# A change to a kernel

A Trainium2 kernel in raw Bass. Each change is traced through the code before it is run; then its result is given, and at the end why.

## The inputs

From the reference program:

~~~python
D_MODEL = 1024
BATCH = 1
SEQ = 256
DEPTH = 2
CONV_DIM = 512
CONV_WIDTH = 31
SB_HEADS = 8
SB_HEAD_DIM = 64
SB_DIM = SB_HEADS * SB_HEAD_DIM
SB_BLOCK = 128
GLA_HEADS = 4
GLA_DK = 128
GLA_DV = 128
GLA_KDIM = GLA_HEADS * GLA_DK
GLA_VDIM = GLA_HEADS * GLA_DV
GLA_GATE_RANK = 16
GLA_GATE_TAU = 16.0
GLA_CHUNK = 64
N_BRANCH = 3
IN_SIZES = (2 * CONV_DIM, 3 * SB_DIM, GLA_KDIM, GLA_KDIM, GLA_VDIM, GLA_VDIM, GLA_GATE_RANK, N_BRANCH * D_MODEL)
IN_COLS = 2 * CONV_DIM + 3 * SB_DIM + 2 * GLA_KDIM + 2 * GLA_VDIM + GLA_GATE_RANK + N_BRANCH * D_MODEL
D_FF = 2816
N_EXPERTS = 8
TOP_K = 2
D_FF_EXPERT = 3584
N_ADA = 6
EPS = 1e-6
kernel_name = 'hybrid_gated_conv_stickbreak_gla_moe'
_drawn_inputs = setup_inputs
def setup_inputs(seed: int = 0) -> dict:
    key = jax.random.key(seed)
    ks = iter(jax.random.split(key, 40))
    def nrm(shape, scale):
        return jax.random.normal(next(ks), shape, jnp.float32) * scale
    def gain(shape):
        return 1.0 + nrm(shape, 0.02)
    L = DEPTH
    ND = (DEPTH + 1) // 2
    NM = DEPTH // 2
    return {
        'x': nrm((BATCH, SEQ, D_MODEL), 1.0),
        'c': nrm((BATCH, D_MODEL), 1.0),
        'ada_w': nrm((L, D_MODEL, N_ADA * D_MODEL), 0.5 * D_MODEL ** -0.5),
        'ada_b': nrm((L, N_ADA * D_MODEL), 0.02),
        'mix_pre_g': gain((L, D_MODEL)),
        'mix_post_g': gain((L, D_MODEL)),
        'ffn_pre_g': gain((L, D_MODEL)),
        'ffn_post_g': gain((L, D_MODEL)),
        'w_in': nrm((L, D_MODEL, IN_COLS), D_MODEL ** -0.5),
        'gla_a2': nrm((L, GLA_GATE_RANK, GLA_KDIM), GLA_GATE_RANK ** -0.5),
        'gla_a_b': nrm((L, GLA_KDIM), 0.02),
        'conv_dw': nrm((L, CONV_WIDTH, CONV_DIM), CONV_WIDTH ** -0.5),
        'conv_dw_b': nrm((L, CONV_DIM), 0.02),
        'conv_ln_g': gain((L, CONV_DIM)),
        'conv_ln_b': nrm((L, CONV_DIM), 0.02),
        'gla_norm_g': gain((L, GLA_VDIM)),
        'w_conv_out': nrm((L, CONV_DIM, D_MODEL), CONV_DIM ** -0.5),
        'w_sb_out': nrm((L, SB_DIM, D_MODEL), SB_DIM ** -0.5),
        'w_gla_out': nrm((L, GLA_VDIM, D_MODEL), GLA_VDIM ** -0.5),
        'w_o': nrm((L, D_MODEL, D_MODEL), D_MODEL ** -0.5),
        'ffn_w_gate': nrm((ND, D_MODEL, D_FF), D_MODEL ** -0.5),
        'ffn_w_up': nrm((ND, D_MODEL, D_FF), D_MODEL ** -0.5),
        'ffn_w_down': nrm((ND, D_FF, D_MODEL), D_FF ** -0.5),
        'router_w': nrm((NM, D_MODEL, N_EXPERTS), D_MODEL ** -0.5),
        'moe_w_gate': nrm((NM, N_EXPERTS, D_MODEL, D_FF_EXPERT), D_MODEL ** -0.5),
        'moe_w_up': nrm((NM, N_EXPERTS, D_MODEL, D_FF_EXPERT), D_MODEL ** -0.5),
        'moe_w_down': nrm((NM, N_EXPERTS, D_FF_EXPERT, D_MODEL), D_FF_EXPERT ** -0.5),
    }
def setup_inputs(seed=0):
    import zlib
    import numpy as np
    out = dict(_drawn_inputs(seed))
    spreads = {}
    factors = {'mix_post_g': 2.83,
     'ffn_post_g': 4.062,
     'gla_a_b': 8.0,
     'conv_dw_b': 4.358,
     'conv_ln_g': 3.386,
     'gla_norm_g': 8.0}
    for name, (base, spread) in spreads.items():
        noise = np.random.default_rng([zlib.crc32(name.encode()), seed]).standard_normal(out[name].shape)
        drawn = base * np.exp(spread * noise) if base else spread * noise
        out[name] = __import__('jax').numpy.asarray(drawn.astype(out[name].dtype))
    for name, factor in factors.items():
        out[name] = (out[name] * factor).astype(out[name].dtype)
    return out
~~~

## The kernel

This version passes the check below. Parts that the changes do not touch are left out, as marked.

~~~python
from contextlib import ExitStack
import concourse.bass as bass
import numpy as np
from concourse import mybir
F32 = mybir.dt.float32
F32R = mybir.dt.float32r
BF16 = mybir.dt.bfloat16
I32 = mybir.dt.int32
U32 = mybir.dt.uint32
ALU = mybir.AluOpType
ACT = mybir.ActivationFunctionType
P = 128
D = 1024
T = 256
DEPTH = 2
KC = D // P
# ... lines 17 to 22 left out
D_FF = 2816
N_EXP = 8
# ... lines 25 to 37 left out
PAIRS = D_FF // 256
# ... lines 39 to 50 left out
def plan():
    units = [("ada", 0, 0, k) for k in range(KC)]
    for layer in range(DEPTH):
        later = [("ada", 0, g, k) for g in (1, 2) for k in range(KC)] if layer == 0 else []
        for u in range(Z_UNITS + G_UNITS):
            units.append(("z", layer, u, 0))
            if later and (u < 9 or u % 2):
                units.append(later.pop(0))
        units += [("out", layer, b, h) for b in (1, 0, 2) for h in range(2)]
        units += [("wo", layer, q, 0) for q in range(4)]
        if layer == 0:
# ... lines 62 to 69 stand in the diff
    return units
PLAN = plan()
N_UNITS = len(PLAN)
W_UNITS = [u for u in PLAN if u[0] != "ada"]
N_W = len(W_UNITS)
POS = {u: n for n, u in enumerate(PLAN)}
WPOS = {u: n for n, u in enumerate(W_UNITS)}
# ... lines 77 to 82 left out
def slots():
    slot, freed, last = {}, {}, [-1] * 4
# ... lines 85 to 97 left out
        last[slot[u]] = w
# ... lines 99 to 113 left out
A_GATES = A_H + 2048
A_Y = A_GATES + 6144
YW = TAPS - 1 + T
A_SQ = A_Y + 4 * YW
A_SK = A_SQ + 1024
A_SV = A_SK + 1024
A_GQ = A_SV + 1024
# ... lines 121 to 125 left out
C_ID, C_ONES, C_LNEG, C_NEG = (A_CONST + P * i for i in range(4))
# ... lines 127 to 133 left out
def program(nc, x_t, vecs, c_row, glr_w, a2, router, stream, experts, out_t):
    with ExitStack() as ctx:
        def sb(name, shape, dt=F32):
            return ctx.enter_context(nc.sbuf_tensor(name, shape, dt))
        def sem(name):
            return ctx.enter_context(nc.semaphore(name))
        raw = sb("raw", [P, RAW, WORDS])
        w_hi2 = sb("w_hi", [P, SPLIT, WORDS], F32R)
        w_lo2 = sb("w_lo", [P, SPLIT, WORDS], F32R)
        ar = sb("arena", [P, A_END])
        acts = sb("acts", [P, 10240 + SHIFT], F32R)
        w_hi = [w_hi2[:, 0, :], w_hi2[:, 1, :], acts[:, 4096:6144], acts[:, 6144:8192]]
        w_lo = [w_lo2[:, 0, :], w_lo2[:, 1, :], acts[:, 8192:10240], acts[:, 8192:10240]]
# ... lines 147 to 152 stand in the diff
        Z = bank[3:5]
        O = bank[5:7]
        M = bank[7]
        def area(at, *dims):
            n = int(np.prod(dims))
            v = ar[:, at:at + n]
            if len(dims) == 2:
                return v.rearrange("p (a b) -> p a b", a=dims[0])
            if len(dims) == 3:
                return v.rearrange("p (a b c) -> p a b c", a=dims[0], b=dims[1])
            return v
# ... lines 164 to 168 left out
        def f32(ap):
            return ap.bitcast(F32)
# ... lines 171 to 190 left out
        ident, ones = area(C_ID, P), area(C_ONES, P)
# ... lines 192 to 206 left out
        ff_hi = [split_area(4096 + 1024 * b, 2, T) for b in range(2)]
        ff_lo = [split_area(4096 + 1024 * b + 512, 2, T) for b in range(2)]
        silu_g = [area(A_Y, 2, T), area(A_Y + 512, 2, T)]
        prod = [area(A_SQ, 2, T), area(A_SQ + 512, 2, T)]
        def bcast(row, n):
            return row.unsqueeze(1).to_broadcast([P, n, T])
        h_tok = area(A_GATES, 2 * D)
        moe_y = area(A_GATES + 2048, KC * T)
# ... lines 215 to 229 stand in the diff
        router_sb = area(A_GQ + 256, KC, N_EXP)
        index = sb("index", [P, 2, 8], U32)
        xe_hi, xe_lo = split_area(SHIFT, KC * P), split_area(SHIFT + 1024, KC * P)
        ye_hi, ye_lo = split_area(SHIFT + 2048, D), split_area(SHIFT + 3072, D)
        sel_t = sb("selection_turned", [P, T], F32R)
        ae_hi = [split_area(SHIFT + 4096 + 1024 * b, 512) for b in range(2)]
        ae_lo = [split_area(SHIFT + 4096 + 1024 * b + 512, 512) for b in range(2)]
        merged = area(A_H, KC, T)
        def flat(buffer):
# ... lines 239 to 244 stand in the diff
        raw_taken = sem("raw_unit_taken")
        consumed = sem("unit_consumed")
# ... lines 247 to 252 left out
        dve_step, act_step, pool_step = sem("dve_step"), sem("act_step"), sem("pool_step")
        norm_squares, norm_sum, norm_root = sem("norm_squares"), sem("norm_sum"), sem("norm_root")
# ... lines 255 to 258 left out
        mask_written = sem("mask_written")
# ... lines 260 to 276 left out
        ff_split, down_done = sem("ffn_split"), sem("ffn_down_done")
# ... lines 278 to 280 left out
        htok_turned, htok_copied = sem("h_turned"), sem("h_tok_copied")
        logits_done, gap_ready, exp_done = sem("logits_done"), sem("logit_gap_ready"), sem("router_exp_done")
        routed, counted, list_ready = sem("routed"), sem("tokens_counted"), sem("overflow_list_ready")
        moe_consts = sem("moe_constants_written")
        sel_ready, sel_turned = sem("selection_ready"), sem("selection_turned")
        gathered, xe_hi_done, xe_split = sem("gathered"), sem("expert_input_high"), sem("expert_input_split")
# ... lines 287 to 290 left out
        sel_zeroed, sel_w_ready = sem("selection_zeroed"), sem("weighted_selection_ready")
# ... lines 292 to 311 left out
        def two(ap):
            return ap.rearrange("p (a b) -> p a b", a=2)
# ... lines 314 to 316 left out
        def moe_unit(step, k, rounds=0):
# ... lines 318 to 320 left out
        def over_steps(eng, body):
            eng.wait_ge(list_ready, 1)
# ... lines 323 to 330 left out
        def _(sp):
# ... lines 332 to 335 left out
            sp.dma_start(cond[0], c_row.to_broadcast([P, D])).then_inc(cond_loaded, 16)
# ... lines 337 to 356 left out
            for half in range(2):
                c = KC // 2 * half
                sp.wait_ge(x_updated, (2 * DEPTH - 1) * KC + c + KC // 2)
# ... lines 360 to 362 left out
        def _(pool):
            pool.memset(neg, -1.0).then_inc(consts, 1)
            pool.memset(ones, 1.0).then_inc(consts, 1)
            pool.memset(ar[:, C_EPS:C_EPS + 8], EPS).then_inc(consts, 1)
            pool.wait_ge(consts, 3)
            pool.affine_select(l_neg, neg, [[-1, P]], ALU.is_ge, 0.0, 0, 1).then_inc(consts, 1)
            pool.affine_select(ident, ones, [[-1, P]], ALU.is_equal, 0.0, 0, 1).then_inc(consts, 1)
            pool.memset(far_or_zero[:, :], 0.0).then_inc(mask_written, 1)
            pool.wait_ge(mask_written, 1)
# ... lines 372 to 377 stand in the diff
                    w = vec(layer, "conv_dw")[:, TAPS * 3 + k:TAPS * 3 + k + 1]
                    src, acc, product = ypad[:, 3, k:k + T], conv_acc[:, 3, :], conv_tmp[:, k % 2, :]
                    if k == 0:
                        pool.tensor_scalar(acc, src, w, vec(layer, "conv_dw_b")[:, 3:4],
                                           ALU.mult, ALU.add).then_inc(pool_taps, 1)
# ... lines 383 to 385 left out
                    pool.tensor_scalar(product, src, w, None, ALU.mult).then_inc(pool_products, 1)
# ... lines 387 to 389 left out
                    pool.tensor_tensor(acc, acc, product, ALU.add).then_inc(pool_taps, 1)
            for layer in range(DEPTH):
                if layer:
                    pool.wait_ge(ff_split, PAIRS)
# ... lines 394 to 399 left out
                both = area(A_GQ, 8, P)
                pool.affine_select(both, both, [[0, 8], [1, P]], ALU.is_ge, 0.0, 0, -1).then_inc(pool_step, 1)
                pool.wait_ge(pool_step, layer + 1)
                pool.memset(both[0:CH, :, CH:P], 0.0).then_inc(sc_masked, 1)
                for q in range(4):
# ... lines 405 to 408 left out
                    pool.tensor_tensor(m, m, gates[:, 2 * q:2 * q + 2, :], ALU.add).then_inc(branch_added, 1)
            pool.wait_ge(c_split, DEPTH)
# ... lines 411 to 417 stand in the diff
            def link(ins):
                steps[0] += 1
                ins.then_inc(act_step, 1)
                act.wait_ge(act_step, steps[0])
# ... lines 422 to 431 left out
            def norm(sums=M):
                norms[0] += 1
                act.wait_ge(norm_sum, norms[0])
                link(act.activation(rt, sums[:, 0:T], ACT.Ln, bias=eps, scale=1.0 / D))
                act.activation(rs, rt, ACT.Exp, scale=-0.5).then_inc(norm_root, 1)
# ... lines 437 to 455 left out
            def copy_unit(u, to, func=ACT.Copy, scale=1.0):
                act.wait_ge(consumed, WPOS[u] + 1)
                b = BANKS[u][0][0]
                act.activation(to, two(bank[b]), func, scale=scale).then_inc(bank_read[b], 1)
# ... lines 460 to 515 left out
            def hook(layer, i):
# ... lines 517 to 556 left out
                if i == 27:
# ... lines 558 to 564 left out
                    act.activation(rt, Z[1][:, 0:T], ACT.Copy, scale=1.0 / CONV).then_inc(mean_copied, 1)
# ... lines 566 to 587 left out
            def dense_norm():
                root_ahead()
                for q in range(4):
                    if q < 3:
                        act.wait_ge(down_done, q + 1)
# ... lines 593 to 617 left out
            for layer in range(DEPTH):
                units = mixer_units(layer)
# ... lines 620 to 630 left out
                if layer == 0:
                    for i, u in enumerate(FFN_UNITS):
# ... lines 633 to 636 left out
                        if i >= LAG:
                            b = FFN_UNITS[i - LAG]
                            if b[0] == "gate":
# ... lines 640 to 643 left out
                            mixer_norms(layer)
                else:
                    for i in (38, 39):
                        moe_hi(0, i - 38)
                        evacuate(layer, i, units[i])
# ... lines 649 to 656 stand in the diff
                act.wait_ge(consumed, moe_unit(step, k, rounds)[3] + 1)
                act.activation(silu_e[odd], bank[2 * odd][:, :], ACT.Silu).then_inc(silu_done, 1)
            def expert_step(step, expert, first=False):
                for k in range(4):
                    if k == 2:
                        expert_result(step)
                    if not (first and k < 3):
# ... lines 664 to 666 left out
                act.activation(sel_t[:, :], bank[5][:, 0:T], ACT.Sign).then_inc(sel_signed, 1)
# ... lines 668 to 681 left out
            def tile_high(step, odd, t):
                act.wait_ge(turned, step * FT + t + 1)
                act.activation(ae_hi[odd], bank[4][:, :], ACT.Copy).then_inc(ae_hi_done, 1)
            def input_high(step, half):
                act.wait_ge(gathered, step * 2 + half + 1)
                act.activation(xe_hi[:, 512 * half:512 * half + 512], (bank[7], bank[2])[half][:, :],
                               ACT.Copy).then_inc(xe_hi_done, 1)
            def expert_result(step):
                act.wait_ge(consumed, step * EU + N_W)
                for half in range(2):
                    act.activation(ye_hi[:, 512 * half:512 * half + 512], bank[5 + half][:, :],
# ... lines 693 to 698 stand in the diff
            n_steps = over_steps(act, expert_step)
            expert_result(n_steps)
            root_ahead()
            for p in range(4):
                act.wait_ge(moe_added, n_steps * 4 + p + 1)
                act.activation(area(A_SQ + 512 * p, 512), moe_y[:, 512 * p:512 * p + 512],
# ... lines 705 to 707 left out
        def _(dve):
            steps, norms = [0], [0]
            def link(ins):
                steps[0] += 1
                ins.then_inc(dve_step, 1)
                dve.wait_ge(dve_step, steps[0])
            def write_lo(u):
                w = WPOS[u]
                dve.wait_ge(hi_written, w + 1)
                dve.tensor_tensor(w_lo[SLOT[u]], raw[:, POS[u] % RAW, :], f32(w_hi[SLOT[u]]),
                                  ALU.subtract).then_inc(raw_taken, 1)
# ... lines 719 to 746 left out
            def split(hi, lo, src, done, value):
                link(dve.tensor_copy(hi, src))
                dve.tensor_tensor(lo, src, f32(hi), ALU.subtract).then_inc(done, 1)
                dve.wait_ge(done, value)
            def reciprocal_rms():
                norms[0] += 1
                dve.wait_ge(norm_root, norms[0])
            def norm_in(layer, a, count, split_too=True):
                if count > 1:
                    reciprocal_rms()
                for c in range(KC + 2):
                    if c < KC:
                        dve.scalar_tensor_tensor(hf[:, c, :], x[:, c, :], mod(layer, a)[:, c:c + 1], rs,
                                                 ALU.mult, ALU.mult).then_inc(h_scaled, 1)
                    if c >= 2 and split_too:
                        dve.wait_ge(h_ready, KC * (count - 1) + c - 1)
                        dve.tensor_tensor(h_lo[:, c - 2, :], hf[:, c - 2, :], f32(h_hi[:, c - 2, :]),
                                          ALU.subtract).then_inc(h_split, 1)
            def norm_out(src, layer, p, count, banks=None):
                reciprocal_rms()
                for c in range(KC + 1):
                    if c < KC:
                        steps[0] += 1
                        of = two(banks[c // 2])[:, c % 2, :] if banks else src[:, c, :]
                        dve.scalar_tensor_tensor(src[:, c, :], of, mod(layer, p)[:, c:c + 1], rs,
                                                 ALU.mult, ALU.mult).then_inc(dve_step, 1)
                    if c:
                        dve.wait_ge(dve_step, steps[0] - (c < KC))
                        dve.tensor_tensor(x[:, c - 1, :], x[:, c - 1, :], src[:, c - 1, :],
                                          ALU.add).then_inc(x_updated, 1)
                dve.wait_ge(x_updated, KC * count)
            def glu(layer, h):
# ... lines 779 to 783 left out
                dve.tensor_tensor(ypad[:, 2 * h:2 * h + 2, TAPS - 1:YW], two(bank[b]), sig,
                                  ALU.mult).then_inc(bank_read[b], 1)
                dve.wait_ge(bank_read[b], before + 1)
            taps_done = {}
            def taps(layer, i):
                for n in range(2):
                    for c in range(3):
                        first = (4, 4, 6)[c]
# ... lines 792 to 877 left out
            def hook(layer, i):
# ... lines 879 to 907 left out
                if i == 29:
# ... lines 909 to 911 left out
                    dve.tensor_tensor(conv_acc, conv_acc, bcast(rs, 4), ALU.mult).then_inc(cv_scaled, 1)
# ... lines 913 to 920 left out
                if i in (35, 36):
                    for q in (2 * i - 70, 2 * i - 69):
                        dve.wait_ge(merged_hi, 4 * layer + q + 1)
                        dve.tensor_tensor(h_lo[:, 2 * q:2 * q + 2, :], merged[:, 2 * q:2 * q + 2, :],
                                          f32(h_hi[:, 2 * q:2 * q + 2, :]), ALU.subtract).then_inc(s_split, 1)
# ... lines 926 to 929 left out
            def moe_lo(step, k, rounds=0):
                slot, _, s, w = moe_unit(step, k, rounds)
                dve.wait_ge(hi_written, w + 1)
                dve.tensor_tensor(expert_lo[s], raw[:, slot, :], f32(expert_hi[s]),
                                  ALU.subtract).then_inc(raw_taken, 1)
            dve.wait_ge(cond_ready, 1)
            order = iter(PLAN)
# ... lines 937 to 947 left out
            for layer in range(DEPTH):
                units = mixer_units(layer)
# ... lines 950 to 967 left out
                if layer == 0:
                    for i, u in enumerate(FFN_UNITS):
# ... lines 970 to 974 left out
                        if i >= LAG and FFN_UNITS[i - LAG][0] == "up":
                            b = FFN_UNITS[i - LAG]
                            t = b[2]
                            wait_read(dve, ("gate", 0, t, 0))
                            dve.wait_ge(consumed, WPOS[b] + 1)
                            bk, before = BANKS[b][0]
                            dve.tensor_tensor(prod[t % 2], two(bank[bk]), silu_g[t % 2],
                                              ALU.mult).then_inc(bank_read[bk], 1)
# ... lines 983 to 993 left out
            def select(column, to, w, ready):
                for t in range(2):
                    col = bass.ds(column + 16 * t, 1)
                    dve.tensor_scalar(to[:, P * t:P * t + P], iota, places_f[:, col], w[:, col],
# ... lines 998 to 1050 stand in the diff
                dve.scalar_tensor_tensor(act_e[odd], bank[2 * odd + 1][:, :], slot_w, silu_e[odd],
                                         ALU.mult, ALU.mult).then_inc(act_done, 1)
            def split_tile(step, odd, t):
                dve.wait_ge(ae_hi_done, step * FT + t + 1)
                dve.tensor_tensor(ae_lo[odd], bank[4][:, :], f32(ae_hi[odd]), ALU.subtract).then_inc(ae_split, 1)
            def split_input(step, half):
                src = (bank[7], bank[2])[half]
                c = 512 * half
                dve.wait_ge(xe_hi_done, step * 2 + half + 1)
                dve.tensor_tensor(xe_lo[:, c:c + 512], src[:, :], f32(xe_hi[:, c:c + 512]),
                                  ALU.subtract).then_inc(xe_split, 1)
            def split_result(step):
                for half in range(2):
                    c = 512 * half
                    dve.wait_ge(ye_copied, step * 2 + half + 1)
                    dve.tensor_tensor(ye_lo[:, c:c + 512], bank[5 + half][:, :], f32(ye_hi[:, c:c + 512]),
                                      ALU.subtract).then_inc(ye_split, 1)
            def add_result(step):
                for p in range(4):
                    dve.wait_ge(scattered, step * 4 + p + 1)
                    to = moe_y[:, 512 * p:512 * p + 512]
                    dve.tensor_tensor(to, to, SCATTER[p][:, :], ALU.add).then_inc(moe_added, 1)
            def expert_step(step, expert, first=False):
                for k in range(4):
                    if k == 2:
                        split_result(step)
# ... lines 1077 to 1082 stand in the diff
                    moe_lo(step, k)
                dve.wait_ge(slot_w_ready, step + 1)
                multiply(step, 3, 0, 0)
# ... lines 1086 to 1091 left out
                select(column, sel, chosen_f, sel_ready)
# ... lines 1093 to 1098 left out
            def tile(step, r, rounds, t, whole):
                for j in range(0 if whole else 2, 6):
                    moe_lo(step, 4 + 6 * r + j, rounds)
                    if j == 2:
                        split_tile(step, r, t - 1)
# ... lines 1104 to 1109 stand in the diff
            n_steps = over_steps(dve, expert_step)
            split_result(n_steps)
            add_result(n_steps)
            norm_out(area(A_GATES + 2048, KC, T), 1, P_F, 2 * DEPTH)
        @block.tensor
        def _(pe):
            norms = [0]
            pe.wait_ge(consts, 5)
            def parts(slot, hi=w_hi, lo=w_lo):
                return ((hi[slot], True), (hi[slot], False), (lo[slot], True))
            def norm_sums(first=0, last=4, squares=squares, sums=M):
                for q in range(first, last):
                    pe.wait_ge(norm_squares, 4 * norms[0] + q + 1)
                    for c in (2 * q, 2 * q + 1):
                        mm = pe.matmul(sums[:, 0:T], ones, squares[:, c, :], start=(c == 0), stop=(c == KC - 1),
                                       skip_group_check=True)
                if last == 4:
                    mm.then_inc(norm_sum, 1)
                    norms[0] += 1
# ... lines 1129 to 1161 left out
            def project_branch(u, hi, lo):
                s = begin(u)
                for c in range(4):
                    out = two(bank[BANKS[u][c // 2][0]])
                    for k in range(4):
                        for n, (w, high) in enumerate(parts(s)):
                            mm = pe.matmul(out[:, c % 2, :], w[:, 512 * k + P * c:512 * k + P * c + P],
                                           (hi if high else lo)[:, k, :],
                                           start=(k == 0 and n == 0), stop=(k == 3 and n == 2))
                mm.then_inc(consumed, 1)
            def project_down(u):
# ... lines 1173 to 1189 stand in the diff
            def stick_z(layer, hh):
                n, c, p = layer * SB_HEADS + hh, hh // 2, 64 * (hh % 2)
                if hh >= 2:
                    pe.wait_ge(att_ready, n - 1)
                q, k = sq[p:p + 64, c, :], sk[p:p + 64, c, :]
                pe.matmul(Z[hh % 2][:, 0:T], k[:, 0:P], q, start=True, stop=False, skip_group_check=True)
                pe.matmul(Z[hh % 2][:, T:T + P], k[:, P:T], q[:, P:T], start=False, stop=False,
                          skip_group_check=True)
                if n == 0:
                    pe.wait_ge(mask_written, 3)
                pe.matmul(two(Z[hh % 2])[:, :, 0:P], one_or_zero[:, :], bcast16(far_or_zero[:, :]), start=False,
                          stop=False, skip_group_check=True).then_inc(z_ready, 1)
            def stick_sum(layer, hh):
# ... lines 1203 to 1206 left out
                pe.matmul(z[:, T:T + P], l_neg, s[:, T:T + P], start=False, stop=True,
                          skip_group_check=True).then_inc(arg_ready, 1)
            def stick_o(layer, hh):
# ... lines 1210 to 1215 left out
                pe.matmul(out[:, 0:T], sv[:, 0, 64 * hh:64 * hh + 64], e[:, 0:T], start=True, stop=False,
                          skip_group_check=True)
                pe.matmul(out[:, P:T], sv[:, 1, 64 * hh:64 * hh + 64], e[:, T:T + P], start=False, stop=True,
                          skip_group_check=True).then_inc(o_ready, 1)
            def low_rank(layer):
                pe.wait_ge(lr_loaded, 32 * (layer + 1))
                pe.wait_ge(norm_root, norms[0])
# ... lines 1223 to 1258 left out
            def gla_out(layer):
                pe.wait_ge(st_ready, layer + 1)
                pe.wait_ge(sc_masked, layer + 1)
                for h in range(GLA_HEADS):
                    out = two(O[h // 2])[:, h % 2, :]
                    for t in range(2):
                        pe.matmul(out[:, P * t:P * t + P], gv[:, t, P * h:P * h + P],
                                  s_t[:, 512 * t + P * h:512 * t + P * h + P], start=(t == 0), stop=False,
                                  skip_group_check=True)
                    for j in range(1, 4):
                        mm = pe.matmul(out[:, CH * j:CH * j + CH], states[j - 1][:, P * h:P * h + P],
                                       e_in[:, h, CH * j:CH * j + CH], start=False, stop=(j == 3),
                                       skip_group_check=True)
# ... lines 1272 to 1310 left out
                if i == 28:
                    conv_sums(layer, conv_tmp, cv_squared, layer + 1, var_ready)
# ... lines 1313 to 1319 stand in the diff
                for i, u in enumerate(mixer_units(layer)):
                    if i == 0:
# ... lines 1322 to 1334 left out
                        project(u, h_hi, h_lo, s_split, 4 * layer, 2)
                    else:
# ... lines 1337 to 1344 stand in the diff
                if layer == 0:
                    for i, u in enumerate(FFN_UNITS):
# ... lines 1347 to 1353 left out
            for k in range(KC):
                pe.wait_ge(h_ready, 3 * KC + k + 1)
                for t in range(2):
# ... lines 1357 to 1375 stand in the diff
                return s
            def gate_up(step, k, b, half, rounds=0):
                s = moe_begin(step, k, rounds)
                for kk in range(4):
                    c = P * (4 * half + kk)
                    for n, (w, high) in enumerate(parts(s, expert_hi, expert_lo)):
                        mm = pe.matmul(bank[b][:, :], (xe_hi if high else xe_lo)[:, c:c + P],
# ... lines 1383 to 1386 left out
            def down(step, k, odd, half, t, first=False, last=False, rounds=0):
# ... lines 1388 to 1390 left out
                for f in range(2):
                    c = P * (2 * half + f)
                    for d in range(2):
                        for n, (w, high) in enumerate(parts(s, expert_hi, expert_lo)):
                            mm = pe.matmul(bank[5 + d][:, :], (ae_hi if high else ae_lo)[odd][:, c:c + P],
# ... lines 1396 to 1398 left out
                                           skip_group_check=True)
# ... lines 1400 to 1415 left out
            def turn_selection(step):
                pe.wait_ge(sel_w_ready, step * 2 + 2)
                for t in range(2):
                    mm = pe.transpose(bank[5][:, P * t:P * t + P], sel_w[:, P * t:P * t + P], ident)
                mm.then_inc(sel_turned, 1)
            def scatter(step):
                pe.wait_ge(ye_split, step * 2 + 2)
                pe.wait_ge(xe_split, step * 2 + 2)
                for p in range(4):
                    for c in range(2):
                        d = P * (2 * p + c)
                        to = SCATTER[p][:, T * c:T * c + T]
                        pe.matmul(to, ye_hi[:, d:d + P], sel_t[:, :], start=True, stop=False)
# ... lines 1429 to 1436 stand in the diff
                for k in range(2):
                    gate_up(step, 2 + k, 1, k)
# ... lines 1439 to 1447 left out
                for half in range(2):
                    down(step, EU - 2 + half, 0, half, FT - 1, last=True)
            def tile(step, r, rounds, t, first):
                k, odd = 4 + 6 * r, 1 - r
                for j in range(2):
                    gate_up(step, k + j, 2 * odd, j, rounds)
                    if first and j == 0:
                        turn(step, 0, 0)
                for j in range(2):
                    gate_up(step, k + 2 + j, 2 * odd + 1, j, rounds)
# ... lines 1458 to 1464 stand in the diff
                expert_step(g, g)
            scatter(over_steps(pe, expert_step))
            norm_sums(squares=area(A_SQ, KC, T), sums=O[0])
def lay_out(inputs):
# ... lines 1469 to 1472 left out
    for layer in range(DEPTH):
# ... lines 1474 to 1502 left out
    for e in range(N_EXP):
# ... lines 1504 to 1509 left out
        units = []
# ... lines 1511 to 1541 left out
~~~

## The check

Each version is built for the chip and then run in the instruction-level simulator with its race detector on. The run must end, and the outputs must be finite and agree with the reference within bounds. A version can fail by a data race, a semaphore race, a deadlock, NaN or inf, wrong values, a read of memory that it has not written, or a refusal by the build. The simulator fills memory that was never written with NaN and refuses most reads of bytes that still belong to an earlier tile.

## Change 1, to the kernel above

~~~diff
--- before.py
+++ after.py
@@ -62,8 +62,10 @@
             later = [("ada", 1, g, k) for g in range(3) for k in range(KC)]
             for t in range(PAIRS + 1):
                 if t < PAIRS:
-                    units += [("gate", 0, t, 0)] + later[:1] + [("up", 0, t, 0)] + later[1:2]
-                    later = later[2:]
+                    between = later[:1] if t else []
+                    later = later[len(between):]
+                    units += [("gate", 0, t, 0)] + between + [("up", 0, t, 0)] + later[:1]
+                    later = later[1:]
                 if t:
                     units += [("down", 0, t - 1, 0)] + later[:1]
                     later = later[1:]
@@ -147,6 +149,8 @@
         expert_hi, expert_lo = list(w_hi), list(w_lo)
         expert_hi[3], expert_lo[3] = acts[:, SHIFT + 6144:SHIFT + 8192], acts[:, SHIFT + 8192:SHIFT + 10240]
         ints = sb("ints", [P, 24], I32)
+        picked = sb("picked", [P, 2, 8], BF16)
+        before_me, all_ones = sb("before_me", [P, P], BF16), sb("all_ones", [P, P], BF16)
         one_or_zero, far_or_zero = sb("one_or_zero", [P, P], BF16), sb("far_or_zero", [P, P], BF16)
         bank = [ctx.enter_context(nc.psum_tensor(f"bank{i}", [P, 512], F32)) for i in range(8)]
         WB = bank[0:3]
@@ -215,15 +219,15 @@
         silu_e = [area(A_GATES + 5120 + 512 * i, 512) for i in range(2)]
         act_e = [area(A_SQ + 512 * i, 512) for i in range(2)]
         sel, sel_w = area(A_SK, T), area(A_SK + 256, T)
-        iota, tril = area(A_SK + 768, P), area(A_SK + 896, P)
-        logits, top = area(A_GQ, 16), area(A_GQ + 16, 2, 8)
+        iota = area(A_SK + 768, P)
+        logits, top = Z[0][:, 0:16], area(A_GQ + 16, 2, 8)
         index_f, iota8 = area(A_GQ + 32, 2, 8), area(A_GQ + 48, 8)
-        pick, pick_f = area(A_GQ + 56, 2, 8), area(A_GQ + 56, 16)
-        comb, comb_f = area(A_GQ + 72, 2, 8), area(A_GQ + 72, 16)
+        both = area(A_GQ + 640, 2, 2, 8)
+        both_w = area(A_GQ + 672, 2, 2, 8)
         places, chosen, weights = (area(A_GQ + 512 + 32 * i, 2, 16) for i in range(3))
         places_f, chosen_f, weights_f = (area(A_GQ + 512 + 32 * i, 32) for i in range(3))
         column_f = area(A_GQ + 608, 12)
-        prob, pick2 = area(A_GQ + 120, 2, 2), area(A_GQ + 124, 2, 8)
+        prob = area(A_GQ + 120, 2, 2)
         over, place8 = area(A_GQ + 140, 8), area(A_GQ + 148, 8)
         list_f, hits = area(A_GQ + 156, 8), area(A_GQ + 164, 8)
         slot_w = area(A_GQ + 180, 1)
@@ -239,6 +243,7 @@
             return buffer.rearrange("p a b -> p (a b)")[:, 0:384]
         SCATTER = (bank[2], bank[3], bank[7], bank[4])
         FB = Z + O
+        TURNS = (0, 2, 1, 3)
         ADA_TURN = (3, 6, 9)
         loaded = [sem(f"unit_loaded_{i}") for i in range(RAW)]
         hi_written = sem("hi_written")
@@ -372,6 +377,8 @@
             pool.affine_select(far_or_zero[:, :], far_or_zero[:, :], [[1, P]], ALU.is_gt, FAR, 0,
                                -1).then_inc(mask_written, 1)
             pool.affine_select(one_or_zero[:, :], ones, [[-1, P]], ALU.is_equal, 0.0, 0, 1).then_inc(mask_written, 1)
+            pool.affine_select(before_me[:, :], ones, [[1, P]], ALU.is_gt, 0.0, 0, -1).then_inc(mask_written, 1)
+            pool.memset(all_ones[:, :], 1.0).then_inc(mask_written, 1)
             products = [0]
             def taps(layer, k0, k1):
                 for k in range(k0, k1):
@@ -411,7 +418,9 @@
             pool.dma_start(router_sb, router).then_inc(router_loaded, 16)
             pool.iota(iota, [[1, P]], 0, 0, allow_small_or_imprecise_dtypes=True).then_inc(moe_consts, 1)
             pool.iota(iota8, [[1, 8]], 0, 0, allow_small_or_imprecise_dtypes=True).then_inc(moe_consts, 1)
-            pool.affine_select(tril, ones, [[1, P]], ALU.is_gt, 0.0, 0, -1).then_inc(moe_consts, 1)
+            pool.memset(f32(sel_t[:, :]), 0.0).then_inc(sel_zeroed, 1)
+            pool.wait_ge(norm_sum, 4 * DEPTH - 1)
+            pool.memset(moe_y, 0.0).then_inc(sel_zeroed, 1)
         @block.scalar
         def _(act):
             steps, norms = [0], [0]
@@ -649,8 +658,8 @@
                     mixer_norms(layer)
             act.wait_ge(gap_ready, 1)
             act.activation(prob[:, :, 1], prob[:, :, 0], ACT.Exp).then_inc(exp_done, 1)
-            for q in range(4):
-                act.wait_ge(htok_turned, q + 1)
+            for n, q in enumerate(TURNS):
+                act.wait_ge(htok_turned, n + 1)
                 act.activation(h_tok[:, 512 * q:512 * q + 512], (O[0], O[1], M, Z[1])[q][:, :],
                                ACT.Copy).then_inc(htok_copied, 1)
             def silu_tile(step, k, odd, rounds=0):
@@ -693,6 +702,8 @@
                                    ACT.Copy).then_inc(ye_copied, 1)
             for half in range(2):
                 input_high(0, half)
+            act.wait_ge(gap_ready, 1)
+            act.activation(prob[:, :, 1], prob[:, :, 0], ACT.Exp).then_inc(exp_done, 1)
             expert_step(0, 0, first=True)
             with act.Fori(1, N_EXP) as g:
                 expert_step(g, g)
@@ -998,53 +1009,49 @@
                                       ALU.is_equal, ALU.mult).then_inc(ready, 1)
             def column_of(step):
                 return dve.value_load(ints[0:1, bass.ds(step + 8, 1)], min_val=0, max_val=15)
-            dve.wait_ge(norm_sum, norms[0])
-            link(dve.memset(moe_y, 0.0))
-            dve.memset(f32(sel_t[:, :]), 0.0).then_inc(sel_zeroed, 1)
-            dve.wait_ge(moe_consts, 3)
+            dve.wait_ge(moe_consts, 2)
             dve.wait_ge(logits_done, 1)
-            link(dve.tensor_copy(logits, Z[0][:, 0:16]))
             for t in range(2):
-                lg = logits[:, 8 * t:8 * t + 8]
-                link(dve.max(top[:, t, :], lg))
-                link(dve.max_index(index[:, t, :], top[:, t, :], lg))
-                link(dve.tensor_copy(index_f[:, t, :], index[:, t, :]))
-                link(dve.tensor_tensor(prob[:, t, 0:1], top[:, t, 1:2], top[:, t, 0:1], ALU.subtract))
-            dve.sem_inc(gap_ready, 1)
-            dve.wait_ge(exp_done, 1)
-            link(dve.tensor_scalar(prob[:, :, 0], prob[:, :, 1], 1.0, None, ALU.add))
-            link(dve.reciprocal(prob[:, :, 0], prob[:, :, 0]))
-            link(dve.tensor_tensor(prob[:, :, 1], prob[:, :, 1], prob[:, :, 0], ALU.mult))
-            for t in range(2):
-                link(dve.tensor_scalar(pick[:, t, :], iota8, index_f[:, t, 0:1], None, ALU.is_equal))
-                link(dve.tensor_scalar(pick2[:, t, :], iota8, index_f[:, t, 1:2], None, ALU.is_equal))
-                link(dve.tensor_scalar(comb[:, t, :], pick[:, t, :], prob[:, t, 0:1], None, ALU.mult))
-                link(dve.scalar_tensor_tensor(comb[:, t, :], pick2[:, t, :], prob[:, t, 1:2],
-                                              comb[:, t, :], ALU.mult, ALU.add))
-                link(dve.tensor_tensor(pick[:, t, :], pick[:, t, :], pick2[:, t, :], ALU.add))
+                link(dve.max(top[:, t, :], logits[:, 8 * t:8 * t + 8]))
+                link(dve.max_index(index[:, t, :], top[:, t, :], logits[:, 8 * t:8 * t + 8]))
+            link(dve.tensor_copy(index_f, index[:, :, :]))
+            link(dve.tensor_tensor(both, iota8.unsqueeze(1).unsqueeze(1).to_broadcast([P, 2, 2, 8]),
+                                   index_f[:, :, 0:2].unsqueeze(3).to_broadcast([P, 2, 2, 8]), ALU.is_equal))
+            link(dve.tensor_tensor(picked[:, :, :], both[:, :, 0, :], both[:, :, 1, :], ALU.add))
             dve.sem_inc(routed, 1)
+            dve.tensor_tensor(prob[:, :, 0:1], top[:, :, 1:2], top[:, :, 0:1], ALU.subtract).then_inc(gap_ready, 1)
             for i in range(2):
-                link(dve.tensor_copy(chosen[:, :, 8 * i:8 * i + 8], pick))
-                link(dve.tensor_copy(weights[:, :, 8 * i:8 * i + 8], comb))
+                link(dve.tensor_tensor(chosen[:, :, 8 * i:8 * i + 8], both[:, :, 0, :], both[:, :, 1, :], ALU.add))
             dve.wait_ge(counted, 1)
             ranks = Z[0][:, 16:32].rearrange("p (a b) -> p a b", a=2)
             link(dve.tensor_copy(places[:, :, 0:8], ranks))
             select(0, sel, chosen_f, sel_ready)
-            select(0, sel_w, weights_f, sel_w_ready)
-            link(dve.tensor_scalar(places[:, :, 8:16], ranks, float(P), None, ALU.subtract))
+            dve.wait_ge(counted, 2)
             link(dve.tensor_scalar(over, Z[0][:, 32:40], float(P), None, ALU.is_gt))
-            link(dve.tensor_tensor_scan(place8, ones[:, 0:8], over, 0.0, ALU.mult, ALU.add))
-            link(dve.tensor_copy(list_f[:, 0:1], place8[:, 7:8]))
-            for j in range(3):
-                link(dve.scalar_tensor_tensor(hits, place8, float(j + 1), over, ALU.is_equal, ALU.mult))
-                link(dve.tensor_tensor(hits, hits, iota8, ALU.mult))
-                link(dve.reduce_sum(list_f[:, j + 1:j + 2], hits, mybir.AxisListType.X))
-            link(dve.tensor_copy(ints[:, 0:4], list_f[:, 0:4]))
-            link(dve.tensor_copy(column_f[:, 0:8], iota8))
-            link(dve.memset(column_f[:, 8:12], 0.0))
-            link(dve.tensor_scalar(column_f[:, 8:11], list_f[:, 1:4], float(N_EXP), None, ALU.add))
-            link(dve.tensor_copy(ints[:, 8:20], column_f))
-            dve.sem_inc(list_ready, 1)
+            def weigh():
+                dve.wait_ge(exp_done, 1)
+                link(dve.tensor_scalar(prob[:, :, 0], prob[:, :, 1], 1.0, None, ALU.add))
+                link(dve.reciprocal(prob[:, :, 0], prob[:, :, 0]))
+                link(dve.tensor_tensor(prob[:, :, 1], prob[:, :, 1], prob[:, :, 0], ALU.mult))
+                link(dve.tensor_tensor(both_w, both, prob.unsqueeze(3).to_broadcast([P, 2, 2, 8]), ALU.mult))
+                for i in range(2):
+                    link(dve.tensor_tensor(weights[:, :, 8 * i:8 * i + 8], both_w[:, :, 0, :], both_w[:, :, 1, :],
+                                           ALU.add))
+                select(0, sel_w, weights_f, sel_w_ready)
+            def list_overflow():
+                link(dve.tensor_scalar(places[:, :, 8:16], places[:, :, 0:8], float(P), None, ALU.subtract))
+                link(dve.tensor_tensor_scan(place8, ones[:, 0:8], over, 0.0, ALU.mult, ALU.add))
+                link(dve.tensor_copy(list_f[:, 0:1], place8[:, 7:8]))
+                for j in range(3):
+                    link(dve.scalar_tensor_tensor(hits, place8, float(j + 1), over, ALU.is_equal, ALU.mult))
+                    link(dve.tensor_tensor(hits, hits, iota8, ALU.mult))
+                    link(dve.reduce_sum(list_f[:, j + 1:j + 2], hits, mybir.AxisListType.X))
+                link(dve.tensor_copy(ints[:, 0:4], list_f[:, 0:4]))
+                link(dve.tensor_copy(column_f[:, 0:8], iota8))
+                link(dve.memset(column_f[:, 8:12], 0.0))
+                link(dve.tensor_scalar(column_f[:, 8:11], list_f[:, 1:4], float(N_EXP), None, ALU.add))
+                link(dve.tensor_copy(ints[:, 8:20], column_f))
+                dve.sem_inc(list_ready, 1)
             def multiply(step, k, odd, t, rounds=0):
                 dve.wait_ge(silu_done, step * FT + t + 1)
                 dve.wait_ge(consumed, moe_unit(step, k, rounds)[3] + 1)
@@ -1077,6 +1084,8 @@
                     if not (first and k < 3):
                         moe_lo(step, k)
                 add_result(step)
+                if first:
+                    list_overflow()
                 dve.wait_ge(sel_signed, step + 1)
                 dve.reduce_sum(slot_w, bank[5][:, 0:T], mybir.AxisListType.X).then_inc(slot_w_ready, 1)
                 for k in (4, 5):
@@ -1104,6 +1113,8 @@
                 multiply(step, 4 + 6 * r + 3, 1 - r, t, rounds)
             for half in range(2):
                 split_input(0, half)
+            weigh()
+            dve.wait_ge(sel_zeroed, 2)
             expert_step(0, 0, first=True)
             with dve.Fori(1, N_EXP) as g:
                 expert_step(g, g)
@@ -1173,17 +1184,21 @@
                 t = u[2]
                 pe.wait_ge(ff_split, t + 1)
                 s = begin(u)
-                for f in range(2):
-                    for c in range(KC):
-                        out = two(FB[c // 2])
-                        for n, (w, high) in enumerate(parts(s)):
-                            first = t == 0 and f == 0 and n == 0 and c % 2 == 0
-                            last = t == PAIRS - 1 and f == 1 and n == 2
-                            mm = pe.matmul(out[:, c % 2, :], w[:, 1024 * f + P * c:1024 * f + P * c + P],
-                                           (ff_hi if high else ff_lo)[t % 2][:, f, :],
-                                           start=first, stop=last, skip_group_check=True)
-                        if t == PAIRS - 1 and f == 1 and c in (1, 3, 5):
-                            mm.then_inc(down_done, 1)
+                order = [(f, c) for f in range(2) for c in range(KC)]
+                if t == PAIRS - 1:
+                    order = [(f, c) for c in range(KC) for f in range(2)]
+                for f, c in order:
+                    out = two(FB[c // 2])
+                    for n, (w, high) in enumerate(parts(s)):
+                        first = t == 0 and f == 0 and n == 0 and c % 2 == 0
+                        last = t == PAIRS - 1 and f == 1 and n == 2
+                        mm = pe.matmul(out[:, c % 2, :], w[:, 1024 * f + P * c:1024 * f + P * c + P],
+                                       (ff_hi if high else ff_lo)[t % 2][:, f, :],
+                                       start=first, stop=last, skip_group_check=True)
+                    if t == PAIRS - 1 and f == 1 and c in (1, 3, 5):
+                        mm.then_inc(down_done, 1)
+                    if t == PAIRS - 1 and f == 1 and c == 5:
+                        norm_sums(0, 1)
                 mm.then_inc(consumed, 1)
             def bcast16(row):
                 return row.unsqueeze(1).to_broadcast([P, 2, P])
@@ -1313,7 +1328,7 @@
             norm_sums()
             for layer in range(DEPTH):
                 if layer:
-                    norm_sums()
+                    norm_sums(1, 4)
                     keep_warm(("gate", 0, PAIRS - 1, 0), 3)
                     norm_sums()
                     keep_warm(("gate", 0, PAIRS - 1, 0), 2)
@@ -1337,8 +1352,8 @@
                         project(u, h_hi, h_lo)
                     hook(layer, i)
                     if i == 38:
-                        norm_sums(0, 1)
-                norm_sums(1, 4)
+                        norm_sums(0, 2)
+                norm_sums(2, 4)
                 keep_warm(("wo", layer, 2, 0), 3)
                 norm_sums()
                 keep_warm(("wo", layer, 2, 0), 2)
@@ -1357,19 +1372,23 @@
                     mm = pe.matmul(Z[0][:, 8 * t:8 * t + 8], hf[:, k, P * t:P * t + P], router_sb[:, k, :],
                                    start=(k == 0 and t == 0), stop=(k == KC - 1), skip_group_check=True)
             mm.then_inc(logits_done, 1)
-            for q in range(4):
+            def turn_h(q):
                 t, half = divmod(q, 2)
                 for c in range(4):
                     mm = pe.transpose((O[0], O[1], M, Z[1])[q][:, P * c:P * c + P],
                                       hf[:, 4 * half + c, P * t:P * t + P], ident)
                 mm.then_inc(htok_turned, 1)
+            turn_h(TURNS[0])
+            turn_h(TURNS[1])
+            pe.wait_ge(mask_written, 5)
             pe.wait_ge(routed, 1)
-            pe.matmul(Z[0][:, 16:24], tril, pick_f[:, 0:8], start=True, stop=True)
-            pe.matmul(Z[0][:, 24:32], ones, pick_f[:, 0:8], start=True, stop=False)
-            pe.matmul(Z[0][:, 24:32], tril, pick_f[:, 8:16], start=False, stop=True)
-            pe.matmul(Z[0][:, 32:40], ones, pick_f[:, 0:8], start=True, stop=False)
-            pe.matmul(Z[0][:, 32:40], ones, pick_f[:, 8:16], start=False, stop=True).then_inc(counted, 1)
-            pe.wait_ge(htok_copied, 4)
+            pe.matmul(Z[0][:, 16:24], before_me[:, :], picked[:, 0, :], start=True, stop=True)
+            pe.matmul(Z[0][:, 24:32], all_ones[:, :], picked[:, 0, :], start=True, stop=False)
+            pe.matmul(Z[0][:, 24:32], before_me[:, :], picked[:, 1, :], start=False, stop=True).then_inc(counted, 1)
+            pe.matmul(Z[0][:, 32:40], all_ones[:, :], picked[:, 0, :], start=True, stop=False)
+            pe.matmul(Z[0][:, 32:40], all_ones[:, :], picked[:, 1, :], start=False, stop=True).then_inc(counted, 1)
+            turn_h(TURNS[2])
+            turn_h(TURNS[3])
             def moe_begin(step, k, rounds=0):
                 _, _, s, w = moe_unit(step, k, rounds)
                 pe.wait_ge(raw_taken, w + N_UNITS - N_W + 1)
@@ -1429,8 +1448,8 @@
                         mm = pe.matmul(to, ye_lo[:, d:d + P], sel_t[:, :], start=False, stop=True)
                     mm.then_inc(scattered, 1)
             def expert_step(step, expert):
-                pe.wait_ge(xe_split, step * 2 + 2)
                 for k in range(2):
+                    pe.wait_ge(xe_split, step * 2 + (1 + k))
                     gate_up(step, k, 0, k)
                 scatter(step)
                 turn_selection(step)
@@ -1458,7 +1477,9 @@
                 down(step, k + 4, 1 - odd, 0, t - 1, first=first, rounds=rounds)
                 down(step, k + 5, 1 - odd, 1, t - 1, rounds=rounds)
                 turn(step, odd, t)
+            pe.wait_ge(htok_copied, 2)
             gather(0, 0)
+            pe.wait_ge(htok_copied, 4)
             gather(0, 1)
             pe.wait_ge(sel_zeroed, 1)
             with pe.Fori(0, N_EXP) as g:
~~~

### Trace

1. Hunks in order.
- `plan()`: in pair t=0 the ada unit between gate and up is dropped (`between = later[:1] if t else []`).
- SBUF: adds `picked` [P,2,8], `before_me` and `all_ones` [P,P], all BF16.
- Areas: `logits` becomes `Z[0][:, 0:16]`. `both` and `both_w` sit at A_GQ+640 and +672. `tril`, `pick`, `comb` and `pick2` go.
- `TURNS = (0, 2, 1, 3)`.
- Pool: two more `mask_written` increments, `tril` removed, memsets of `sel_t` and `moe_y` with `sel_zeroed`.
- Act: copies follow TURNS; a `gap_ready` wait and an Exp are added after `input_high`.
- DVE: routing rewritten, with `weigh()` and `list_overflow()` moved later.
- PE: last `project_down` reordered with `norm_sums(0, 1)` inside; norm ranges shifted; counting matmuls in bf16 with two `counted` increments; `xe_split` and `htok_copied` waits split.

2. Plan. For t=0, `between` is empty, so the list gains gate, up and one ada unit. For t=1, `between` is one unit, up gets one and down gets one. There are 24 ada units: 1 + 3 per pair gives 1, 4, 7, ..., 22 after t=7, and 24 within t=8. All are placed before PAIRS=11 ends, so the unit count is unchanged. Slot assignment is derived from PLAN in partly omitted lines.

3. New tensors. Growth is 32 + 256 + 256 bytes per partition, which is small; the total cannot be formed. `before_me` and `all_ones` are written by Pool as increments 4 and 5 of `mask_written`, and PE waits for 5 before using them. `stick_z` waits for 3, reached after the same first three mask writes. `picked` is written by a linked DVE add before `routed`. Closed.

4. Areas. `router_sb` covers A_GQ+256..320. `places`, `chosen` and `weights` cover 512..608, `column_f` 608..620, `both` 640..672 and `both_w` 672..704. They are disjoint and fit the 1024 words implied by the preceding layout, though the line of the next area is left out. The broadcast operands have three free dimensions (2,2,8) and equal shapes. `index_f[:, :, 0:2].unsqueeze(3)` gives [token half, choice, 8], agreeing with `both`. `prob.unsqueeze(3)` has the same meaning: index 0 is the top probability, index 1 the second. Values close.

5. Does DVE legally read the logits in PSUM? `dve.wait_ge(logits_done, 1)` precedes `max` and `max_index`. Each takes one PSUM tensor, and `top` is in SBUF. PE meanwhile turns into O[0] and M, other banks, and waits for `routed` before touching Z[0] again. The logits are last read before `routed`. Closed.

6. Counting. PE writes Z[0] columns 16:24 and 24:32 and increments `counted` to 1 on the third matmul. It then issues at once:
`pe.matmul(Z[0][:, 32:40], all_ones[:, :], picked[:, 0, :], start=True, stop=False)`
and a second one that carries `counted` to 2. DVE does:
`dve.wait_ge(counted, 1)` then `link(dve.tensor_copy(places[:, :, 0:8], ranks))`, with `ranks = Z[0][:, 16:32]...`.
Is anything holding PE's writes to 32:40 until DVE's read has finished? PE has no wait between the third and fourth matmuls, and DVE waits for `counted` 2 only after its read and the first `select`. So a TensorE write and a VectorE read of one bank, all four quadrants, are unordered. The columns are disjoint, but the Trainium skill's PSUM page says a different address in the same bank and quadrant still collides. In the old version one `counted` followed all five matmuls. This is a bank conflict left open.

7. How likely is overlap in step 6? Each matmul has 8 columns, and PE may complete the last two soon after the third; DVE is released by the third's completion. The two are close in time, and no line separates them. Whether the detector sees it depends on how it treats disjoint columns of a bank.

8. The Exp. The context retains, after the layer loop:
`act.wait_ge(gap_ready, 1)` / `act.activation(prob[:, :, 1], prob[:, :, 0], ACT.Exp).then_inc(exp_done, 1)`.
The diff adds the same two lines after `input_high(0, half)`. So Exp now runs twice: E1 before the h copies, E2 after the input conversions. `gap_ready` is incremented once, to 1, so neither blocks; `exp_done` goes to 1 at E1 and 2 at E2.

9. DVE side. After `split_input(0, 0)` and `split_input(0, 1)` it calls `weigh()`:
`dve.wait_ge(exp_done, 1)`, then `tensor_scalar(prob[:, :, 0], prob[:, :, 1], 1.0, None, ALU.add)`, `reciprocal` into `prob[:, :, 0]`, and a multiply into `prob[:, :, 1]`.
The wait of 1 is met by E1, long before. Does another wait cover E2? `split_input(0, 1)` waits for `xe_hi_done` 2, which the last `input_high` increments; E2 is issued after that one. No wait names `exp_done` 2. Thus E2's read of `prob[:, :, 0]` is unordered with DVE's overwrite of it, and E2's write of `prob[:, :, 1]` is unordered with DVE's read and overwrite.

10. Could timing hide it? The split subtract of 512 PSUM columns on DVE is long, and a four-element Exp starts meanwhile, so E2 will often finish first with the same value. Ordering, however, exists nowhere; if E2 came late, it would exponentiate 1+p or its reciprocal and give wrong weights. A detector following semaphores reports this on every schedule.

11. Hangs. DVE reaches `gap_ready` needing only `moe_consts` 2 and `logits_done`; Pool still gives two constants. E1 is released, Act copies in PE's turn order, and PE's `htok_copied` 2 covers q=0 and q=2, which are O[0] and M, token half 0 and token half 1 of the first feature half. `gather(0, 0)` uses that half. `sel_zeroed` reaches 2 from Pool, needed by DVE before adding into `moe_y`. `list_ready` comes inside the first expert step, before `over_steps`. No cycle is visible.

12. Pool memset. It waits for `norm_sum` 7: one initial, two per layer's mixer, one after the dense FFN, one more at layer 1's entry, which totals 1+2+2+2=7. It is the last norm before the router, matching the old wait on DVE's count as far as printed.

13. Norm and down. In the last down, each c finishes both f, and `down_done` increments fall at c=1,3,5 in order. `norm_sums(0, 1)` after c=5 waits for squares of q=0, which Act makes after `down_done` 1, already given. The later `norm_sums(1, 4)` completes the group and increments once. `norm_sums(0, 2)` at i=38 needs Act's second square; the line producing it is left out.

14. `xe_split` 1 then 2 for k=0, 1: `gate_up` k reads columns of half k only. Closed.

15. Weighing: the duplicated Exp against `weigh()` on `prob` is unordered on every schedule; the Z[0] write against DVE's read of the same bank is met earlier in the program. Both are the same class. The forecast is a data race.

Verdict before the run: it fails with a data race (chance of passing: 6 in 100).

### Result

The version failed with a data race.

~~~text
PsumBankConflict: PSUM bank conflict (core 0): DVE READ(bank3) and the earlier PE WRITE(bank3) both use PSUM bank 3, partitions 0-31, and nothing orders them: the earlier instruction is PE instruction #5792 and engine DVE is only synchronized with PE instructions through #5790.
Prior Instruction I-10794 :  PE Matmult out=[dt.float32@bank3_set+32:[[512, 128], [1, 8]]] in=[dt.bfloat16@picked_set+8:[[16, 128], [1, 8]], dt.bfloat16@all_ones_set:[[128, 128], [1, 128]]] start_tensor_calc=False stop_tensor_calc=True tile_size=(128, 128) tile_position=(0, 0)  update:S[tokens_counted]++1
Current Instruction I-3671 : DVE TensorCopy wait:S[tokens_counted]>=1 out=[dt.float32@arena_set+14968:[[21744, 128], [16, 2], [1, 8]]] in=[dt.float32@bank3_set+16:[[512, 128], [1, 16]]]  update:S[dve_step]++1
~~~

## Trying a fix

Step 6 found it: I-10794, PE #5792, writes `Z[0][:, 32:40]`, while I-3671 reads columns 16:32 of bank 3, synchronized only through #5790. The read needs `counted` 2. Steps 8 to 10 found the doubled Exp; removing the earlier one keeps the later placement and orders `prob`.

~~~diff
--- before.py
+++ after.py
@@ -657,6 +657,4 @@
                         evacuate(layer, i, units[i])
                     mixer_norms(layer)
-            act.wait_ge(gap_ready, 1)
-            act.activation(prob[:, :, 1], prob[:, :, 0], ACT.Exp).then_inc(exp_done, 1)
             for n, q in enumerate(TURNS):
                 act.wait_ge(htok_turned, n + 1)
@@ -1023,9 +1021,8 @@
             for i in range(2):
                 link(dve.tensor_tensor(chosen[:, :, 8 * i:8 * i + 8], both[:, :, 0, :], both[:, :, 1, :], ALU.add))
-            dve.wait_ge(counted, 1)
+            dve.wait_ge(counted, 2)
             ranks = Z[0][:, 16:32].rearrange("p (a b) -> p a b", a=2)
             link(dve.tensor_copy(places[:, :, 0:8], ranks))
             select(0, sel, chosen_f, sel_ready)
-            dve.wait_ge(counted, 2)
             link(dve.tensor_scalar(over, Z[0][:, 32:40], float(P), None, ALU.is_gt))
             def weigh():
~~~

All five counting matmuls now precede DVE's first read of bank 3, and PE next turns into `O[1]` and `Z[1]`. The one remaining Exp gives `exp_done` 1, so `weigh()` follows it. Its gathers need `sel_ready` but, as far as printed, not the weighted selection, so no cycle appears. The risk is a conflict hidden until now, such as Pool's `moe_y` memset or an early norm, whose neighbouring lines are left out. A pass is likely. Chance of passing: 80 in 100.

The patched version passed the check.

The run confirms that both edits together pass the check; neither was run alone, and the patched version was not run on a chip. The patch cures the fault. It gives up the rank copy's overlap with the last two matmuls; writing those counts to a free bank would keep it. "DVE's first read of bank 3" is false: `dve.max` already read `logits` there. The first read after the counting is meant. What the gathers need was guessed from left-out lines.

## Why change 1 failed

The message and the Trainium skill's page on PSUM give the deciding rule: two engines may not use one bank × quadrant unordered, even at disjoint columns. The starting kernel was protected because it raised `counted` once, after all five matmuls.

The second fault has its own rule. A wait for at least 1 is met by the first increment, so it orders nothing against a second Exp that raises the same semaphore later.

A run on a chip could go wrong. The page reports `PSUM_COLLISION` and wrong read data when such accesses overlap.

The trace in hindsight. Step 6 decided it: it names the bank, both sides, and the missing wait after the third matmul. Step 7's doubt about disjoint columns is settled by the message.

Steps 8 to 10 name a second fault. No run reported it, since the bank conflict came first. The patched version does not have it: it deletes the earlier Exp, leaving one increment of `exp_done`.

Step 10 has a false detail: `prob[:, :, 1]` is [P, 2], so the Exp covers two elements per partition, not four; its conclusion does not depend on this. Steps 2, 11, 12 and 13 rest partly on left-out lines: slot assignment, `gather`, part of the norms' surroundings, and Act's squares.

To carry over. When one completion count is split so that a reader can start earlier, check whether the producer's remaining PSUM writes land in the bank and quadrant being read, even at other columns. When an instruction is moved together with its increment, check that the old copy is gone, or the wait can be met by the wrong one.
